# A change to a kernel

A Trainium2 kernel in Tile. Each change is traced through the code before it is run; then its result is given, and at the end why.

## The inputs

From the reference program:

~~~python
D_MODEL = 2048
BATCH = 1
SEQ = 256
DEPTH = 2
GRID_W = 64
CTX_LEN = 256
D_MIX = D_MODEL
D_CONV = D_MIX // 4
D_ATTN = D_MIX // 2
D_POOL = D_MIX // 4
N_HEADS = 8
V_DIM = D_ATTN // N_HEADS
QK_DIM = V_DIM // 2
ATTN_SCALE = QK_DIM ** -0.5
Q_BLOCK = 128
CONV_W = 3
POOL_WINDOWS = (2, 4, 8, 16)
N_POOL_GROUPS = 4
POOL_GROUP = D_POOL // N_POOL_GROUPS
ROPE_THETA = 10000.0
LN_EPS = 1e-5
RMS_EPS = 1e-5
DEEPNORM_ALPHA = (2 * DEPTH) ** 0.25
DEEPNORM_BETA = (8 * DEPTH) ** -0.25
SPLIT_SIZES = (D_CONV, D_CONV, D_CONV, D_CONV, D_ATTN, D_ATTN, D_ATTN, D_ATTN, D_POOL, D_POOL)
SPLIT_POINTS = tuple(int(s) for s in np.cumsum(SPLIT_SIZES)[:-1])
D_IN = sum(SPLIT_SIZES)
ATT_K_OFF = 4 * D_CONV + D_ATTN
ATT_V_END = 4 * D_CONV + 3 * D_ATTN
DEPTH_2 = 1
HEAD_DIM = 128
N_HEADS_MOBA = D_MODEL // (2 * HEAD_DIM)
N_HEADS_FOX = D_MODEL // (2 * HEAD_DIM)
MOBA_WIDTH = N_HEADS_MOBA * HEAD_DIM
FOX_WIDTH = N_HEADS_FOX * HEAD_DIM
MOBA_BLOCK = 256
MOBA_TOPK = 3
def setup_inputs(seed=0):
    out = dict(first_inputs(seed))
    for name, value in second_inputs(seed + 1).items():
        if name != "x":
            out[name + "_2"] = value
    return out
def setup_inputs(seed=0):
    import zlib
    import numpy as np
    out = dict(_drawn_inputs(seed))
    spreads = {}
    factors = {'ctx': 2.933,
     'b_mod': 5.718,
     'lam_q1': 8.0,
     'lam_k1': 8.0,
     'lam_q2': 8.0,
     'lam_k2': 8.0,
     'subln_g': 8.0,
     'pool_scale': 8.0,
     'norm_mix_g_2': 5.645,
     'norm_mlp_g_2': 3.241,
     'norm_final_g_2': 2.764}
    for name, (base, spread) in spreads.items():
        noise = np.random.default_rng([zlib.crc32(name.encode()), seed]).standard_normal(out[name].shape)
        drawn = base * np.exp(spread * noise) if base else spread * noise
        out[name] = __import__('jax').numpy.asarray(drawn.astype(out[name].dtype))
    for name, factor in factors.items():
        out[name] = (out[name] * factor).astype(out[name].dtype)
    return out
~~~

## The kernel

This version passes the check below. Parts that the changes do not touch are left out, as marked.

~~~python
import math
from collections import deque
from contextlib import ExitStack
import numpy as np
import concourse.bass as bass
import concourse.tile as tile
from concourse import mybir
from concourse.masks import make_identity
from concourse._compat import with_exitstack
F32 = mybir.dt.float32
F32R = mybir.dt.float32r
AF = mybir.ActivationFunctionType
ALU = mybir.AluOpType
AX = mybir.AxisListType
PSUM = bass.MemoryType.PSUM
P = 128
D = 2048
KT = D // P
T = 256
NH = 8
ALPHA = 4.0 ** 0.25
LN_EPS = 1e-5
RMS_EPS = 1e-5
RMS_EPS_2 = 1e-6
QK_SCALE = 64.0 ** -0.5
HD_SCALE = 128.0 ** -0.5
LAM_INIT = [0.8 - 0.6 * math.exp(-0.3 * l) for l in range(2)]
WINDOWS = (2, 4, 8, 16)
NEG = -1.0e30
SWAP16 = [(i + 16) % 32 for i in range(32)]
CHUNK = 2
JS = 1
N_SIDE = (3, 6, 2, 2)
LOOKAHEAD = 2
SM = {}
_o = 0
for _n, _w in (("c", 32), ("bm", 64), ("cw", 24), ("sg", 2), ("ps", 8), ("lng", 16), ("lnb", 16),
               ("nmg", 16), ("nlg", 16), ("bf", 1)):
    SM[_n] = (_o, _o + _w)
    _o += _w
SM_W = _o
CS = {}
_o = 0
for _n, _w in (("sel2", 2), ("rc", 256), ("rs", 256), ("al", 512), ("fm", 512), ("hs", 1024)):
    CS[_n] = (_o, _o + _w)
    _o += _w
CS_W = _o
CS_1 = CS["al"][0]
@with_exitstack
def tile_two_blocks(ctx: ExitStack, tc: tile.TileContext, a: dict, out: bass.AP):
    nc = tc.nc
    pool = lambda name, bufs, **kw: ctx.enter_context(tc.tile_pool(name=name, bufs=bufs, **kw))
    cst = pool("cst", 1)
    p_wr = pool("wr", 3)
    p_wh = pool("wh", 3)
    p_wl = pool("wl", 3)
    p_ah = pool("ah", 4)
    p_al = pool("al", 4)
    p32 = pool("p32", 20)
    p_pp = pool("pp", 4)
# ... lines 61 to 67 left out
    ps_ax = pool("psax", 3, space=PSUM)
    dram = pool("dram", 1, space=bass.MemoryType.DRAM)
    mm = nc.tensor.matmul
    V, S, G = nc.vector, nc.scalar, nc.gpsimd
    def t32():
        return p32.tile([P, 512], F32, tag="p32", name="p32")
    def tmp(w=512):
        return p_tmp.tile([P, 512], F32, tag="tmp", name="tmp")[:, :w]
    def acc():
        return ps_mm.tile([P, 512], F32, tag="mm", name="acc")
    def aux():
        return ps_ax.tile([P, 512], F32, tag="ax", name="aux")
    def qs_tile():
        return p_qs.tile([P, 544], F32, tag="qs", name="qs")
    def small(w):
        return p_sm.tile([P, 16], F32, tag="small", name="small", bufs=24)[:, :w]
    sm = cst.tile([P, SM_W], F32, name="sm")
    S.dma_start(sm, a["sm"])
    cs = cst.tile([P, CS_1], F32, name="cs")
    S.dma_start(cs, a["cs"][:, :CS_1])
    def smc(n, i=0, w=1):
        return sm[:, SM[n][0] + i:SM[n][0] + i + w]
    def csc(n):
        return cs[:, CS[n][0]:CS[n][1]]
    ident = cst.tile([P, P], F32, name="ident")
    make_identity(nc, ident)
    mhalf = cst.tile([P, 16], F32, name="mhalf")
    G.memset(mhalf, -0.5)
    def rsqrt(v):
        r = small(v.shape[-1])
        G.tensor_tensor(r, v, mhalf[:, :v.shape[-1]], op=ALU.pow)
        return r
    lvt = tmp()
    lv = lvt.rearrange("p (a b c d) -> p a b c d", a=2, b=2, c=2)
    S.dma_start(lvt, bass.AP(tensor=a["lam"].tensor, offset=a["lam"].offset, ap=[[0, P], [1, 512]]))
    lp = tmp(256).rearrange("p (c d) -> p c d", d=64)
    V.tensor_mul(lp.rearrange("p (a b) d -> p a b d", a=2), lv[:, :, :, 0], lv[:, :, :, 1])
    ls = small(4)
    V.reduce_sum(ls, lp, axis=AX.X)
    le = small(4)
    S.activation(le, ls, AF.Exp)
    lam = cst.tile([P, 2], F32, name="lam")
    for l in range(2):
        V.tensor_sub(lam[:, l:l + 1], le[:, 2 * l:2 * l + 1], le[:, 2 * l + 1:2 * l + 2])
        V.tensor_scalar(lam[:, l:l + 1], lam[:, l:l + 1], LAM_INIT[l], None, op0=ALU.add)
    sgs = cst.tile([P, 2], F32, name="sgs")
    for l in range(2):
        V.tensor_scalar(sgs[:, l:l + 1], smc("sg", l), 1.0 - LAM_INIT[l], None, op0=ALU.mult)
    cc2 = cst.tile([P, KT, 2], F32, name="cc2")
    S.activation(cc2, smc("c", 0, 32).rearrange("p (k s) -> p k s", s=2), AF.Silu)
    csil = p_pp.tile([P, 512], F32, tag="pp", name="csil").rearrange("p (k m) -> p k m", m=32)
    G.memset(csil, 0.0)
    V.tensor_copy(csil[:, :, 0:2], cc2)
    ones = cst.tile([P, 32], F32, name="ones")
    G.memset(ones, 1.0)
    stream = deque()
    ready = deque()
    deferred = []
    def w_ap(name):
        n, *i = name
        return a[n][i[0]] if i else a[n]
    def entries(name, col0, ncols, korder, fn=None, nk=CHUNK):
        w = w_ap(name)
        return [(w, k0, nk, col0, ncols, fn and fn(k0)) for k0 in korder]
    def plan(*args):
        stream.extend(entries(*args))
    def weave(main, side, n_main, n_side):
        side, due = deque(side), 0
        for e in main:
            stream.append(e)
            due += n_side
            while due >= n_main:
                due -= n_main
                if side:
                    stream.append(side.popleft())
        return list(side)
    def fetch():
        w, k0, nk, col0, ncols, fn = stream.popleft()
        src = w[k0 * P:(k0 + nk) * P, col0:col0 + ncols].rearrange("(k p) n -> p k n", p=P)
        if fn:
            tag = fn.tag
            raw = (p_wr if tag == "raw" else p_wm).tile([P, CHUNK * 512], F32, tag=tag, name="mod")
# ... lines 150 to 154 left out
        raw = cut(p_wr.tile([P, CHUNK * 512], F32, tag="raw", name="raw"))
        nc.sync.dma_start(raw, src)
        hi = cut(p_wh.tile([P, CHUNK * 512], F32R, tag="hi", name="hi"))
        lo = cut(p_wl.tile([P, CHUNK * 512], F32R, tag="lo", name="lo"))
# ... lines 159 to 161 left out
    def fill():
        while stream and (sum(not callable(r[1]) for r in ready) < LOOKAHEAD):
            fn = stream[0][5]
            if fn and sum(callable(r[1]) and r[1].tag == fn.tag for r in ready) >= 2:
                break
            fetch()
    def side():
        fill()
        while ready and callable(ready[0][1]):
            raw, fn = ready.popleft()
            fn(raw)
            fill()
        for d in list(deferred):
            d[0] -= 1
            if d[0] <= 0:
                deferred.remove(d)
                d[1]()
    def wget():
        side()
        r = ready.popleft()
        fill()
        return r
    bgq = deque()
    def bg(n=1):
        while n and bgq:
            try:
                next(bgq[0])
                n -= 1
            except StopIteration:
                bgq.popleft()
    pace = [1, 0]
    def bg_step():
        pace[1] += 1
        if pace[1] >= pace[0]:
            pace[1] = 0
            bg()
    def drain(gen=None):
        while bgq and (gen is None or gen in bgq):
            bg()
    def later(gen):
        bgq.append(gen)
        return gen
    K16 = list(range(0, KT, CHUNK))
    def mm3(ps, lh, ll, rh, rl, start, stop):
        mm(ps, lh, rh, start=start, stop=False)
        mm(ps, lh, rl, start=False, stop=False)
        mm(ps, ll, rh, start=False, stop=stop)
    def lin_b(act, tok, consume, ncols=512, korder=K16, mid=None):
        ntok = tok.stop - tok.start
        nb = [(b * P, min(P, ncols - b * P)) for b in range((ncols + P - 1) // P)]
        ps = [acc() for _ in nb]
        for k0 in korder:
            hi, lo = wget()
            last = k0 == korder[-1]
            for (c, w), p in zip(nb, ps):
                for kk in range(CHUNK):
                    ah, al = act[k0 + kk]
                    mm3(p[:w, :ntok], hi[:, kk, c:c + w], lo[:, kk, c:c + w], ah[:, tok], al[:, tok],
                        k0 == korder[0] and kk == 0, last and kk == CHUNK - 1)
                if last:
                    consume(c // P, p[:w, :ntok])
            side()
            bg_step()
            if mid:
                mid(k0)
    def lin_a(act, tiles, consume, korder=K16, mid=None):
        ps = [acc() for _ in tiles]
        for k0 in korder:
            hi, lo = wget()
            last = k0 == korder[-1]
            nk, n = hi.shape[1:]
            for i, t in enumerate(tiles):
                for kk in range(nk):
                    ah, al = act[k0 + kk]
                    mm3(ps[i][:, :n], ah[:, t * P:(t + 1) * P], al[:, t * P:(t + 1) * P], hi[:, kk], lo[:, kk],
                        k0 == korder[0] and kk == 0, last and kk == nk - 1)
                if last:
                    consume(i, ps[i][:, :n])
            side()
            bg_step()
            if mid:
                mid(k0)
    class Act:
        def __init__(self, n, w):
            self.w, self.per = w, 2048 // w
            self.t = [(p_ah.tile([P, 2048], F32R, tag="ah", name="ah"), p_al.tile([P, 2048], F32R, tag="al", name="al"))
                      for _ in range(n // self.per)]
        def __getitem__(self, kt):
            j = (kt % self.per) * self.w
            return tuple(t[:, j:j + self.w] for t in self.t[kt // self.per])
        def block(self, kt, n, sl):
            j = (kt % self.per) * self.w
            return tuple(t[:, j:j + n * self.w].rearrange("p (k t) -> p k t", t=self.w)[:, :, sl]
                         for t in self.t[kt // self.per])
    new_act = Act
    def split(dst, src):
        h, lo = dst
        S.copy(h, src)
        V.tensor_sub(lo, src, h)
    scol = [cst.tile([P, KT, 2, 2], F32, name=f"scol{l}") for l in range(2)]
    grow = [dram.tile([2, D], F32, name=f"grow{l}") for l in range(2)]
    def set_cols(l, which, kt, n, ps):
        bias = smc("bm", l * 32 + which * KT + kt, n)[:, :, None].to_broadcast([P, n, 2])
        V.scalar_tensor_tensor(scol[l][:, kt:kt + n, :, which], ps[:, 0:2 * n].rearrange("p (b s) -> p b s", s=2),
                               float(which), bias, op0=ALU.add, op1=ALU.add)
    def mod_first(which, kt, n):
        st = {}
        ncols = n * P
        nk = CHUNK * 512 // ncols
        order = list(range(0, KT, nk))
        def fn(k0):
            def step(raw):
                if k0 == 0:
                    st["ps"] = aux()
                ps = st["ps"]
                for kk in range(nk):
                    k = k0 + kk
                    j = k % 4
                    mm(ps[32 * j:32 * j + 32, :ncols], csil[:, k, :], raw[:, kk, :], start=k < 4, stop=k >= KT - 4)
                if k0 == order[-1]:
                    r = tmp()
                    S.copy(r[:, :ncols], ps[:, :ncols])
                    st["r"] = r
                    deferred.append([2, finish])
            step.tag = ("mod", "raw")[k0 // nk % 2]
            return step
        def finish():
            ps = aux()
            for b in range(n):
                mm(ps[:, 2 * b:2 * b + 2], st["r"][:, b * P:(b + 1) * P], csc("sel2"), start=True, stop=True)
            set_cols(0, which, kt, n, ps)
        return entries(("w_mod", 0), which * D + kt * P, ncols, order, fn, nk)
    def mod_side(l, nt, streams=(0, 1), wait=5):
        st = {}
        def fn(k0):
            def step(raw):
                if k0 == 0:
                    for s in streams:
                        st[s] = p_ma.tile([P, 512], F32, tag=f"ma{s}", name=f"ma{s}")
                for kk in range(CHUNK):
                    k = k0 + kk
                    for s in streams:
                        if k == 0:
                            V.tensor_scalar(st[s], raw[:, kk, :], cc2[:, k, s:s + 1], None, op0=ALU.mult)
                        else:
                            V.scalar_tensor_tensor(st[s], raw[:, kk, :], cc2[:, k, s:s + 1], st[s], op0=ALU.mult,
                                                   op1=ALU.add)
                if k0 == K16[-1]:
                    deferred.append([wait, cols if nt < 8 else gate])
            step.tag = "mod"
            return step
        def cols():
            ps = aux()
            for b in range(4):
                for s in streams:
                    mm(ps[:, 2 * b + s:2 * b + s + 1], st[s][:, b * P:(b + 1) * P], ones[:, 0:1], start=True, stop=True)
            set_cols(l, nt // 4, nt % 4 * 4, 4, ps)
        def gate():
            o = (nt - 8) * 512
            br = tmp()
            S.dma_start(br[:64], bass.AP(tensor=a["b_mod"].tensor, offset=a["b_mod"].offset + l * 3 * D + 2 * D + o,
                                         ap=[[0, 64], [1, 512]]))
            ps = aux()
            for s in streams:
                mm(ps[32 * s:32 * s + 32, :], ones, st[s], start=True, stop=True)
            for s in streams:
                V.tensor_add(br[32 * s:32 * s + 32], ps[32 * s:32 * s + 32, :], br[32 * s:32 * s + 32])
                S.dma_start(grow[l][s:s + 1, o:o + 512], br[32 * s:32 * s + 1])
        return entries(("w_mod", l), nt * 512, 512, K16, fn)
    O = dict(cu=0, cb=512, cc=1024, cg=1536, q=2048, k=3072, v=4096, ag=5120, pu=6144, pg=6656)
    L_FIRST = [("v", 0), ("k", 0), ("q", 0), ("ag", 0), ("cu", 0)]
    L_REST = [("cc", 0), ("v", 1), ("k", 1), ("q", 1), ("ag", 1), ("cb", 0), ("cg", 0), ("pu", 0), ("pg", 0)]
    NTS = [nt for j in range(4) for nt in (j, 4 + j)]
    GROUPS = [(0, 2), (2, 2), (4, 4), (8, 4), (12, 4)]
    def layer_entries(l, names):
        return [e for n, g in names for e in entries(("w_in", l), O[n] + 512 * g, 512, K16)]
    BLOCKS = [(0, 512), (512, 512), (1024, 512), (1536, 256), (1792, 256)]
    KB = {512: K16, 256: list(range(0, KT, 2 * CHUNK))}
    def block_entries(name):
        return [e for c0, n in BLOCKS for e in entries(name, c0, n, KB[n], nk=CHUNK * 512 // n)]
    side0 = [e for nt in range(8, 12) for e in mod_side(0, nt)]
    side1 = [e for nt in NTS for e in mod_side(1, nt)]
    side2 = [e for nt in range(8, 12) for e in mod_side(1, nt, (1,))]
    srcs = [("ctx", 0), ("ctx", 1), ("x", 0), ("x", 1)]
    hT = new_act(KT, 512)
    def xload(kt, n):
        pcs = []
        for name, i in srcs:
            t = qs_tile()[:, :512]
            nc.sync.dma_start(t[:, :n * P], a[name][i * P:(i + 1) * P, kt * P:(kt + n) * P])
            pcs.append(t)
        return pcs
    def modulate(kt, pcs, b):
        ps = aux()
        for i in range(4):
            nc.tensor.transpose(ps[:, i * P:(i + 1) * P], pcs[i][:, b * P:(b + 1) * P], ident)
        f = tmp()
        for s in range(2):
            V.tensor_scalar(f[:, s * T:(s + 1) * T], ps[:, s * T:(s + 1) * T],
                            scol[0][:, kt + b, s, 1:2], scol[0][:, kt + b, s, 0:1], op0=ALU.mult, op1=ALU.add)
        split(hT[kt + b], f)
    ALL, CTX, X = slice(0, 512), slice(0, 256), slice(256, 512)
    def layer(l, hT):
        both = l == 0
        NT = 512 if both else 256
        ns = 2 if both else 1
        qs = ALL if both else X
        Y = {}
        st = {}
        def y_tile(i):
            if both:
                Y[i] = t32()
            else:
                if i % 2 == 0:
                    st["y", i // 2] = t32()
                Y[i] = st["y", i // 2][:, (i % 2) * T:(i % 2 + 1) * T]
            return Y[i]
        def pair(name, i):
            if both:
                return t32()
            if i % 2 == 0:
                st[name, i // 2] = t32()
            return st[name, i // 2][:, (i % 2) * T:(i % 2 + 1) * T]
        def rope(t):
            s, m = tmp(T), tmp(T)
            V.stream_shuffle(s, t, SWAP16)
            V.tensor_mul(s, s, csc("rs"))
            G.tensor_mul(m, t, csc("rc"))
            V.tensor_add(t, m, s)
        vt, kt_, qt_ = {}, {}, {}
        def do_v(g):
            def c(i, ps):
                vt[i, g] = t32()
                S.copy(vt[i, g], ps)
            lin_a(hT, [0, 1, 2, 3], c)
        def do_k(g):
            def c(b, ps):
                t = kt_[4 * g + b] = t32()
                S.copy(t, ps)
                rope(t[:, X])
            lin_b(hT, ALL, c)
        def do_q(g):
            def c(b, ps):
                t = qt_[4 * g + b] = pair("q", 4 * g + b)
                S.copy(t, ps)
                rope(t[:, X] if both else t)
            lin_b(hT, qs, c)
        def do_ag(g):
            def c(b, ps):
                S.activation(y_tile(4 + 4 * g + b), ps, AF.Silu)
            lin_b(hT, qs, c)
        def sh(t):
            return t.rearrange("p (s t) -> p s t", s=ns)
        def do_cu(_):
            def c(b, ps):
                S.copy(y_tile(b), ps)
            lin_b(hT, qs, c)
        def do_cc(_):
            def c(b, ps):
                v = tmp(NT)
                V.tensor_mul(v, ps, Y[b])
                w = lambda i: smc("cw", l * 12 + b * 3 + i)
                S.activation(Y[b], v, AF.Copy, scale=w(1))
                y3, v3 = sh(Y[b]), sh(v)
                V.scalar_tensor_tensor(y3[:, :, 1:], v3[:, :, :T - 1], w(0), y3[:, :, 1:], op0=ALU.mult, op1=ALU.add)
                V.scalar_tensor_tensor(y3[:, :, :T - 1], v3[:, :, 1:], w(2), y3[:, :, :T - 1], op0=ALU.mult,
                                       op1=ALU.add)
            lin_b(hT, qs, c)
        def do_cb(_):
            def c(b, ps):
                V.tensor_mul(Y[b], ps, Y[b])
            lin_b(hT, qs, c)
        def do_cg(_):
            def c(b, ps):
                s = tmp(NT)
                S.activation(s, ps, AF.Silu)
                G.tensor_mul(Y[b], Y[b], s)
            lin_b(hT, qs, c)
        def do_pu(_):
            pw = p_at.tile([P, 512], F32, tag="aT", name="pw", bufs=5).rearrange("p (g d) -> p g d", g=4)
            S.dma_start(pw, a["pool_w"][l].rearrange("g c d -> c g d"))
            PADW = 272
            def c(b, ps):
                u = qs_tile().rearrange("p (s t) -> p s t", s=2)[:, :ns]
                G.memset(u[:, :, 0:8], 0.0)
                G.memset(u[:, :, 264:272], 0.0)
                S.copy(u[:, :, 8:264], sh(ps))
                w = WINDOWS[b]
                cur, d, valid = u, 1, 0
                while d < w:
                    nx = qs_tile().rearrange("p (s t) -> p s t", s=2)[:, :ns]
                    valid += d
                    V.tensor_add(nx[:, :, valid:], cur[:, :, valid:], cur[:, :, valid - d:PADW - d])
                    cur, d = nx, 2 * d
                o = 8 + w // 2 - 1
                ic = tmp(T)
                S.dma_start(ic, bass.AP(tensor=a["invc"].tensor, offset=a["invc"].offset + b * T,
                                        ap=[[0, P], [1, T]]))
                dd = tmp(NT)
                V.tensor_mul(sh(dd), cur[:, :, o:o + T], ic[:, None, :].to_broadcast([P, ns, T]))
                V.tensor_sub(sh(dd), sh(dd), u[:, :, 8:264])
                def finish(y=y_tile(12 + b)):
                    pp = aux()
                    mm(pp[:, :NT], pw[:, b, :], dd, start=True, stop=True)
                    S.activation(y, pp[:, :NT], AF.Copy, scale=smc("ps", l * 4 + b))
                deferred.append([3 + b, finish])
            lin_b(hT, qs, c)
        def do_pg(_):
            def c(b, ps):
                s = tmp(NT)
                S.activation(s, ps, AF.Silu)
                G.tensor_mul(Y[12 + b], Y[12 + b], s)
            lin_b(hT, qs, c)
        JOBS = [(0, 0, 256), (128, 1, 256), (256, 2, 512), (384, 3, 512)] if both else [(0, 0, 512), (128, 1, 512)]
        NJ = len(JOBS)
        def parts(h):
# ... lines 478 to 480 left out
            L, H = slice(0, 64), slice(64, P)
# ... lines 482 to 489 left out
        def scores(h, qk, job):
# ... lines 491 to 503 left out
            for i in range(2):
                t = p_pp.tile([P, 512], F32, tag="pp", name="pp")[:, :nk]
# ... lines 506 to 514 left out
        def transp(job, e):
            nk = job[2]
            p = aux()
            for kt in range(nk // P):
                nc.tensor.transpose(p[:, kt * P:(kt + 1) * P], e[:, kt * P:(kt + 1) * P], ident)
            t = p_at.tile([P, 512], F32, tag="aT", name="aT", bufs=5)
            S.copy(t[:, :nk], p[:, :nk])
            return t
# ... lines 523 to 539 left out
        def outputs(h, at):
            p = aux()
            for o in range(NJ):
                nc.tensor.transpose(p[:, o * P:(o + 1) * P], at[:, o * P:(o + 1) * P], ident)
            V.scalar_tensor_tensor(Y[4 + h], p[:, :NJ * P], sgs[:, l:l + 1], Y[4 + h], op0=ALU.mult, op1=ALU.mult)
# ... lines 545 to 568 left out
        def products_first():
# ... lines 570 to 575 left out
            for j, (kt, n) in enumerate(GROUPS):
# ... lines 577 to 580 left out
                for m, (name, g) in enumerate(L_FIRST):
                    def c(i, ps):
                        if j == 0:
                            t = parts[name, i] = t32()
                            S.copy(t, ps)
                            return
                        t = parts[name, i]
                        V.tensor_add(t, ps, t)
                        if nxt:
                            return
                        if name == "v":
                            vt[i, g] = t
                        elif name == "ag":
                            Y[4 + i] = t
                            S.activation(t, t, AF.Silu)
                        elif name == "cu":
                            Y[i] = t
                        else:
                            (kt_ if name == "k" else qt_)[i] = t
                            rope(t[:, X])
                    def mid(k0):
                        if nxt and (m, k0) == ((3, kt) if n == 2 else (4, kt)):
                            for b in range(nxt[1]):
                                modulate(nxt[0], pcs, b)
                    if name == "v":
                        lin_a(hT, [0, 1, 2, 3], c, korder=korder, mid=mid)
                    else:
                        lin_b(hT, ALL, c, korder=korder, mid=mid)
                    if name == "q" and not nxt:
                        later(attention(range(4)))
        if both:
            products_first()
        for name, g in (L_REST if both else L_FIRST + L_REST):
            if not both and name == "k":
                pace[0] = 2
            if (name, g) == ("q", 1):
# ... lines 617 to 623 left out
    def mix_out(l, Y, resid):
        both = l == 0
        y = new_act(16, 512 if both else 256)
        for k in range(KT):
            split(y[k], Y[k])
        tiles = [0, 1, 2, 3] if both else [0, 1]
        z = {}
        stats = [p_sm.tile([P, len(BLOCKS), 6], F32, tag="bn", name="bn", bufs=4) for _ in tiles]
        for m, (c0, n) in enumerate(BLOCKS):
            nt, o = divmod(c0, 512)
            if o == 0:
                gate = {st: row(grow[l], st * D + nt * 512) for st in ((0, 1) if both else (1,))}
                for i in tiles:
                    z[i, nt] = t32()
                    G.dma_start(z[i, nt], resid(i, nt))
            def c(i, ps):
                g = gate[i // 2 if both else 1][:, o:o + n]
                x = z[i, nt][:, o:o + n]
                t = tmp(n)
                V.tensor_mul(t, ps, g)
                V.scalar_tensor_tensor(x, x, ALPHA, t, op0=ALU.mult, op1=ALU.add)
                V.bn_stats(stats[i][:, m, :], x)
            lin_a(y, tiles, c, korder=KB[n])
        return z, stats
    def ln_coef(stats):
        n = len(stats)
        mv = small(2 * n).rearrange("p (i c) -> p i c", c=2)
        for i in range(n):
            V.bn_aggr(mv[:, i, :], stats[i].rearrange("p a b -> p (a b)"))
        v, nb = small(n), small(n)
        V.tensor_scalar(v, mv[:, :, 1], LN_EPS, None, op0=ALU.add)
        r = rsqrt(v)
        V.scalar_tensor_tensor(nb, mv[:, :, 0], -1.0, r, op0=ALU.mult, op1=ALU.mult)
        return [(mv[:, i, 0:1], r[:, i:i + 1], nb[:, i:i + 1]) for i in range(n)]
    def row(src, off, t=None):
        if t is None:
            t = p_pp.tile([P, 512], F32, tag="pp", name="row")
        G.dma_start(t, bass.AP(tensor=src.tensor, offset=src.offset + off, ap=[[0, P], [1, 512]]))
        return t
    def rows(src, off=0):
        return [row(src, off + nt * 512, t32()) for nt in range(4)]
    stream.extend(mod_first(1, *GROUPS[0]) + mod_first(0, *GROUPS[0]))
    for j, (kt, n) in enumerate(GROUPS):
        w = [e for name, g in L_FIRST for e in entries(("w_in", 0), O[name] + 512 * g, 512, range(kt, kt + n, CHUNK))]
        if j + 1 < len(GROUPS):
            kt, n = GROUPS[j + 1]
            m = mod_side(0, kt // 4, wait=2) if j >= JS else mod_first(0, kt, n)
            m += mod_first(1, kt, n)
            rest = weave(w, m, 1, N_SIDE[j])
            assert not rest
        else:
            side0 = weave(w, side0, 1, 1)
    rest = weave(layer_entries(0, L_REST) + block_entries(("w_out", 0)), side0 + side1, 1, 1)
    assert not rest
    rest = weave(layer_entries(1, L_FIRST + L_REST), side2, 3, 1)
    assert not rest
    stream.extend(block_entries(("w_out", 1)))
    Y = layer(0, hT)
    ins = [a["ctx"], a["ctx"], a["x"], a["x"]]
    z, stats = mix_out(0, Y, lambda i, nt: ins[i][(i % 2) * P:(i % 2 + 1) * P, nt * 512:(nt + 1) * 512])
    fs = cst.tile([P, KT, 2], F32, name="fs")
    fb = cst.tile([P, KT, 2], F32, name="fb")
    bc = lambda n: smc(n, 0, 16)[:, :, None].to_broadcast([P, KT, 2])
    V.tensor_mul(fs, scol[1][:, :, :, 1], bc("lng"))
    V.tensor_mul(fb, scol[1][:, :, :, 1], bc("lnb"))
    V.tensor_add(fb, fb, scol[1][:, :, :, 0])
    x1 = dram.tile([T, D], F32, name="x1")
    hT = new_act(KT, 512)
    coef = ln_coef(stats)
    def next_layer():
        for nt in range(4):
            for i, (m, r, nb) in enumerate(coef):
                if i % 2:
                    S.activation(z[i, nt], z[i, nt], AF.Identity, scale=r, bias=nb)
                else:
                    V.tensor_scalar(z[i, nt], z[i, nt], r, nb, op0=ALU.mult, op1=ALU.add)
            for b in range(4):
                kt = 4 * nt + b
                ps = aux()
                for i in range(4):
                    nc.tensor.transpose(ps[:, i * P:(i + 1) * P], z[i, nt][:, b * P:(b + 1) * P], ident)
                f = tmp()
                S.activation(f[:, CTX], ps[:, CTX], AF.Identity, scale=fs[:, kt, 0:1], bias=fb[:, kt, 0:1])
                V.tensor_scalar(f[:, X], ps[:, X], fs[:, kt, 1:2], fb[:, kt, 1:2], op0=ALU.mult, op1=ALU.add)
                split(hT[kt], f)
                if b % 2:
# ... lines 710 to 718 left out
    Y = layer(1, hT)
# ... lines 720 to 745 left out
    def square_sum(x, ss, i, m):
        S.activation(tmp(x.shape[-1]), x, AF.Square, accum_out=ss[:, 5 * i + m:5 * i + m + 1])
    def rms(ss):
        s1, v = small(2), small(2)
        V.reduce_sum(s1, ss.rearrange("p (i c) -> p i c", c=5), axis=AX.X)
        V.tensor_scalar(v, s1, 1.0 / D, RMS_EPS_2, op0=ALU.mult, op1=ALU.add)
        r = rsqrt(v)
        return [r[:, i:i + 1] for i in range(2)]
    def norm_T(act, xs, rs, gain):
        for nt in range(4):
            n = []
            for i in range(2):
                t = t32()
                if i:
                    S.activation(t, xs[i, nt], AF.Copy, scale=rs[i])
                else:
                    V.tensor_scalar(t, xs[i, nt], rs[i], None, op0=ALU.mult)
                n.append(t)
            for b in range(4):
                kt = nt * 4 + b
                ps = aux()
                for i in range(2):
                    nc.tensor.transpose(ps[:, i * P:(i + 1) * P], n[i][:, b * P:(b + 1) * P], ident)
                h, lo = act[kt]
                S.activation(h, ps[:, :T], AF.Copy, scale=smc(gain, kt))
                V.scalar_tensor_tensor(lo, ps[:, :T], smc(gain, kt), h, op0=ALU.mult, op1=ALU.subtract)
                if b % 2:
                    yield
    x2 = z
    ss = small(10)
    G.memset(ss, 0.0)
    coef = ln_coef(stats)
    hn = new_act(KT, 256)
    by_pool = [(1, 2), (1, 3)]
    for i, nt in by_pool:
        t = x2[i, nt]
        S.activation(t, t, AF.Identity, scale=coef[i][1], bias=coef[i][2])
        G.tensor_mul(t, t, lng1[nt])
        G.tensor_add(t, t, lnb1[nt])
    for i, nt in [(0, 0), (0, 1), (0, 2), (0, 3), (1, 0), (1, 1)]:
        t = x2[i, nt]
        V.scalar_tensor_tensor(t, t, coef[i][0], lng1[nt], op0=ALU.subtract, op1=ALU.mult)
        V.scalar_tensor_tensor(t, t, coef[i][1], lnb1[nt], op0=ALU.mult, op1=ALU.add)
        square_sum(t, ss, i, nt)
    for i, nt in by_pool:
# ... lines 791 to 793 left out
    TK = slice(0, 256)
    st = {}
    def pair(name, i):
        if i % 2 == 0:
            st[name, i // 2] = t32()
        return st[name, i // 2][:, (i % 2) * T:(i % 2 + 1) * T]
    qk = {}
    vv = {}
    def do_qk(n, g):
        def c(b, ps):
            t = qk[n, 4 * g + b] = pair(n, 4 * g + b)
            if n[0] == "q":
                S.activation(t, ps, AF.Copy, scale=HD_SCALE)
            else:
                S.copy(t, ps)
        lin_b(hn, TK, c)
    def do_vv(n, g):
        def c(i, ps):
            vv[n, i, g] = qs_tile()[:, :512] if n == "va" else t32()
            S.copy(vv[n, i, g], ps)
        lin_a(hn, [0, 1], c)
    fc = cst.tile([P, T], F32, name="fc")
    fcol = cst.tile([P, 2, NH], F32, name="fcol")
    def do_f():
        def c(b, ps):
            G.memset(fc, 0.0)
            f, e, fone = tmp(T), tmp(T), tmp(T)
            V.tensor_scalar(f[:NH], ps, sm[:NH, SM["bf"][0]:SM["bf"][1]], None, op0=ALU.add)
            S.activation(e[:NH], f[:NH], AF.Abs)
            S.activation(e[:NH], e[:NH], AF.Exp, scale=-1.0)
            S.activation(e[:NH], e[:NH], AF.Ln, bias=1.0)
            V.scalar_tensor_tensor(f[:NH], f[:NH], 0.0, e[:NH], op0=ALU.min, op1=ALU.subtract)
            G.memset(fone, 1.0)
            V.tensor_tensor_scan(fc[:NH], fone[:NH], f[:NH], 0.0, op0=ALU.mult, op1=ALU.add)
            p = aux()
            for i in range(2):
                nc.tensor.transpose(p[:, i * P:(i + 1) * P], fc[:, i * P:(i + 1) * P], ident)
                S.copy(fcol[:, i, :], p[:, i * P:i * P + NH])
        lin_b(hn, TK, c, ncols=8)
    btab = {}
    for n in ("al", "fm", "hs"):
        o, e = CS[n]
        btab[n] = []
        for c0 in range(o, e, 512):
            t = qs_tile()[:, :512]
            G.dma_start(t, a["cs"][:, c0:c0 + 512])
            btab[n].append(t)
    def scores2(kind, h, i):
        q, k = qk["q" + kind, h], qk["k" + kind, h]
        nk = (i + 1) * P
        p = aux()
        mm(p[:, :nk], q[:, i * P:(i + 1) * P], k[:, 0:nk], start=True, stop=True)
        e = p_pp.tile([P, 512], F32, tag="pp", name="pp")[:, :nk]
        if kind == "a":
            slope = 2.0 ** (-8.0 * (h + 1) / NH)
            V.scalar_tensor_tensor(e, btab["al"][0][:, i * T:i * T + nk], slope, p[:, :nk], op0=ALU.mult, op1=ALU.add)
        else:
            cp = aux()
            mm(cp[:, :nk], btab["hs"][h // 4][:, (h % 4) * P:(h % 4 + 1) * P], fc[:, 0:nk], start=True, stop=True)
            V.scalar_tensor_tensor(e, btab["fm"][0][:, i * T:i * T + nk], fcol[:, i, h:h + 1], p[:, :nk],
                                   op0=ALU.add, op1=ALU.add)
            V.tensor_add(e, e, cp[:, :nk])
        mx, s, r = small(1), small(1), small(1)
        V.reduce_max(mx, e, axis=AX.X)
        V.tensor_scalar(mx, mx, -1.0, None, op0=ALU.mult)
        S.activation(e, e, AF.Exp, bias=mx, accum_out=s)
        V.reciprocal(r, s)
        V.tensor_scalar(e, e, r, None, op0=ALU.mult)
        return e
    def transp2(e0, e1):
        p = aux()
        nc.tensor.transpose(p[:, 0:P], e0, ident)
        for kt in range(2):
            nc.tensor.transpose(p[:, P + kt * P:P + (kt + 1) * P], e1[:, kt * P:(kt + 1) * P], ident)
        t = p_at.tile([P, 512], F32, tag="aT", name="aT", bufs=5)
        S.copy(t[:, :3 * P], p[:, :3 * P])
        return t
    def values2(kind, h, t, dst):
        g, hc = divmod(h, 4)
        vs = [vv["v" + kind, i, g][:, hc * P:(hc + 1) * P] for i in range(2)]
        p = aux()
        mm(p[:, 0:T], vs[0], t[:, 0:T], start=True, stop=False)
        mm(p[:, P:T], vs[1], t[:, T:T + P], start=False, stop=True)
        split(dst[h], p[:, :T])
    def attention2(kind, dst):
        es, aT = {}, {}
        for n in range(NH + 2):
            if n < NH:
                es[n] = [scores2(kind, n, i) for i in range(2)]
            yield
            if 0 <= n - 2:
                values2(kind, n - 2, aT.pop(n - 2), dst)
            if 0 <= n - 1 < NH:
                aT[n - 1] = transp2(*es.pop(n - 1))
            yield
    aA = aB = None
    for n, g in ORDER2:
        if n == "f":
# ... lines 892 to 905 left out
        def c(b, ps):
            sga[4 * j + b] = t = pair("sga", 4 * j + b)
            S.activation(t, ps, AF.Sigmoid)
        lin_b(hn, TK, c)
    for j in range(4):
        def c(b, ps):
            V.tensor_mul(sga[4 * j + b], ps, sga[4 * j + b])
# ... lines 913 to 915 left out
    for j in range(4):
        sgb = {}
        def c(b, ps):
            sgb[b] = pair("sgb", b)
            S.activation(sgb[b], ps, AF.Sigmoid)
        lin_b(hn, TK, c)
        def c(b, ps):
            t = sgb[b]
            V.tensor_mul(t, ps, t)
            G.tensor_add(t, t, sga[4 * j + b])
            split(mg[4 * j + b], t)
        lin_b(aB, TK, c, korder=K8)
    ss = small(10)
    for m, (c0, n) in enumerate(BLOCKS):
        def c(i, ps):
            t = x2[i, c0 // 512][:, c0 % 512:c0 % 512 + n]
            V.tensor_add(t, ps, t)
            square_sum(t, ss, i, m)
        lin_a(mg, [0, 1], c, korder=KB[n])
    hm = new_act(KT, 256)
    later(norm_T(hm, x2, rms(ss), "nlg"))
    bg(2)
    nfg = rows(a["norm_final_g_2"])
    ss = small(10)
    for q in range(4):
        u = new_act(16, 256)
        for j in range(4):
            def c(b, ps):
                t = tmp(T)
                S.activation(t, ps, AF.Relu)
                G.tensor_mul(t, t, t)
                split(u[4 * j + b], t)
            lin_b(hm, TK, c)
        for m, (c0, n) in enumerate(BLOCKS if q == 3 else [(512 * j, 512) for j in range(4)]):
            def c(i, ps):
                nt, o = divmod(c0, 512)
                t = x2[i, nt][:, o:o + n]
                V.tensor_add(t, ps, t)
                if q == 3:
                    square_sum(t, ss, i, m)
                    (V if nt == 3 else G).tensor_mul(t, t, nfg[nt][:, o:o + n])
            lin_a(u, [0, 1], c, korder=KB[n])
    for i, r in enumerate(rms(ss)):
        for nt in range(4):
            t = x2[i, nt]
            if nt % 2:
                S.activation(t, t, AF.Copy, scale=r)
            else:
                V.tensor_scalar(t, t, r, None, op0=ALU.mult)
            nc.sync.dma_start(out[i * P:(i + 1) * P, nt * 512:(nt + 1) * 512], t)
def _constants():
    cs = np.zeros((P, CS_W), np.float32)
    def put(n, v):
        cs[:, CS[n][0]:CS[n][1]] = v.reshape(P, -1)
    p = np.arange(P)
    put("sel2", (p[:, None] % 32 == np.arange(2)[None, :]).astype(np.float32))
    n = 16
    inv = (np.float32(10000.0) ** (-np.arange(n, dtype=np.float32) / np.float32(n))).astype(np.float32)
    pos = np.arange(T)
    row, col = (pos // 64).astype(np.float32), (pos % 64).astype(np.float32)
    j = p % 16
    ang = np.where(((p % 64) // 32 == 0)[:, None], row[None, :], col[None, :]).astype(np.float32) * inv[j][:, None]
    put("rc", np.cos(ang.astype(np.float64)).astype(np.float32))
    sgn = np.where((p % 32) // 16 == 0, -1.0, 1.0)[:, None]
    put("rs", (sgn * np.sin(ang.astype(np.float64))).astype(np.float32))
    q = np.arange(T)
    dist = (q[:, None] - q[None, :]).astype(np.float32)
    al = np.where(dist >= 0, -np.abs(dist), NEG).astype(np.float32)
    fm = np.where(dist >= 0, 0.0, NEG).astype(np.float32)
    put("al", al.reshape(2, P, T).transpose(1, 0, 2))
    put("fm", fm.reshape(2, P, T).transpose(1, 0, 2))
    hs = np.zeros((P, NH, P), np.float32)
    for h in range(NH):
        hs[h, h, :] = -1.0
    put("hs", hs)
    invc = np.zeros((4, T), np.float32)
    for i, w in enumerate(WINDOWS):
        lo, hi = np.clip(q - w // 2, 0, T), np.clip(q + w - w // 2, 0, T)
        invc[i] = 1.0 / (hi - lo).astype(np.float32)
    return cs, invc
_BIG = ["ctx", "w_mod", "b_mod", "w_in", "pool_w", "w_out", "ln_g", "ln_b", "w_in_2", "w_proj_a_2", "w_proj_b_2",
        "w_out_2", "w_up_2", "w_down_2", "norm_final_g_2"]
def _layout(i):
    arr = {n: np.ascontiguousarray(i[n]) for n in _BIG}
    arr["x"] = np.ascontiguousarray(i["x"][0])
    arr["ctx"] = np.ascontiguousarray(i["ctx"][0])
    sm = np.zeros((P, SM_W), np.float32)
    def put(n, v):
        sm[:, SM[n][0]:SM[n][1]] = v.reshape(P, -1)
    cols = lambda v: np.asarray(v).reshape(-1, P).T
    put("c", np.stack([cols(i["c_ctx"]), cols(i["c"][0])], axis=2))
    put("bm", np.concatenate([cols(i["b_mod"][l][:2 * D]) for l in range(2)], axis=1))
    put("cw", np.stack([np.asarray(i["conv_w"][l]).reshape(3, 4, P).transpose(2, 1, 0) for l in range(2)], axis=1))
    put("sg", np.asarray(i["subln_g"]).T)
    put("ps", np.stack([cols(i["pool_scale"][l]) for l in range(2)], axis=1))
    put("lng", cols(i["ln_g"][0]))
    put("lnb", cols(i["ln_b"][0]))
    put("nmg", cols(i["norm_mix_g_2"]))
    put("nlg", cols(i["norm_mlp_g_2"]))
    sm[:NH, SM["bf"][0]] = i["b_forget_2"]
    arr["sm"] = sm
    arr["lam"] = np.ascontiguousarray(np.stack([np.stack([i["lam_q1"][l], i["lam_k1"][l], i["lam_q2"][l],
                                                          i["lam_k2"][l]]) for l in range(2)]))
    arr["cs"], arr["invc"] = _constants()
    return arr
def kernel(**inputs):
# ... lines 1022 to 1026 left out
    for name, v in arr.items():
        arrays[f"in_{name}_dram"] = v
        args[name] = nc.dram_tensor(f"in_{name}_dram", v.shape, mybir.dt.from_np(v.dtype), kind="ExternalInput").ap()
    out = nc.dram_tensor("out_0_dram", (T, D), F32, kind="ExternalOutput").ap()
# ... lines 1031 to 1035 left out
~~~

## The check

Each version is built for the chip and then run in the instruction-level simulator with its race detector on. The run must end, and the outputs must be finite and agree with the reference within bounds. A version can fail by a data race, a semaphore race, a deadlock, NaN or inf, wrong values, a read of memory that it has not written, or a refusal by the build. The simulator fills memory that was never written with NaN and refuses most reads of bytes that still belong to an earlier tile. Tile gives a tile its slot at its first write; tiles of one tag take their slots in the order in which the code first writes them, while other ready work may be reordered; a deadlock over slots is found when the kernel is built.

## Change 1, to the kernel above

~~~diff
--- before.py
+++ after.py
@@ -29,8 +29,7 @@
 NEG = -1.0e30
 SWAP16 = [(i + 16) % 32 for i in range(32)]
 CHUNK = 2
-JS = 1
-N_SIDE = (3, 6, 2, 2)
+N_SIDE = (12, 24, 8, 8)
 LOOKAHEAD = 2
 SM = {}
 _o = 0
@@ -41,7 +40,7 @@
 SM_W = _o
 CS = {}
 _o = 0
-for _n, _w in (("sel2", 2), ("rc", 256), ("rs", 256), ("al", 512), ("fm", 512), ("hs", 1024)):
+for _n, _w in (("rc", 256), ("rs", 256), ("al", 512), ("fm", 512)):
     CS[_n] = (_o, _o + _w)
     _o += _w
 CS_W = _o
@@ -260,10 +259,11 @@
         V.tensor_sub(lo, src, h)
     scol = [cst.tile([P, KT, 2, 2], F32, name=f"scol{l}") for l in range(2)]
     grow = [dram.tile([2, D], F32, name=f"grow{l}") for l in range(2)]
-    def set_cols(l, which, kt, n, ps):
+    cols_set = set()
+    def set_cols(l, which, kt, n, sums):
+        cols_set.update((l, which, k) for k in range(kt, kt + n))
         bias = smc("bm", l * 32 + which * KT + kt, n)[:, :, None].to_broadcast([P, n, 2])
-        V.scalar_tensor_tensor(scol[l][:, kt:kt + n, :, which], ps[:, 0:2 * n].rearrange("p (b s) -> p b s", s=2),
-                               float(which), bias, op0=ALU.add, op1=ALU.add)
+        V.scalar_tensor_tensor(scol[l][:, kt:kt + n, :, which], sums, float(which), bias, op0=ALU.add, op1=ALU.add)
     def mod_first(which, kt, n):
         st = {}
         ncols = n * P
@@ -288,8 +288,10 @@
         def finish():
             ps = aux()
             for b in range(n):
-                mm(ps[:, 2 * b:2 * b + 2], st["r"][:, b * P:(b + 1) * P], csc("sel2"), start=True, stop=True)
-            set_cols(0, which, kt, n, ps)
+                nc.tensor.transpose(ps[:, b * P:(b + 1) * P], st["r"][:, b * P:(b + 1) * P], ident)
+            sums = small(2 * n).rearrange("p (b s) -> p b s", s=2)
+            V.reduce_sum(sums, ps[:, :n * P].rearrange("p (b j s) -> p b s j", b=n, j=4)[:, :, :2, :], axis=AX.X)
+            set_cols(0, which, kt, n, sums)
         return entries(("w_mod", 0), which * D + kt * P, ncols, order, fn, nk)
     def mod_side(l, nt, streams=(0, 1), wait=5):
         st = {}
@@ -312,10 +314,16 @@
             return step
         def cols():
             ps = aux()
-            for b in range(4):
-                for s in streams:
-                    mm(ps[:, 2 * b + s:2 * b + s + 1], st[s][:, b * P:(b + 1) * P], ones[:, 0:1], start=True, stop=True)
-            set_cols(l, nt // 4, nt % 4 * 4, 4, ps)
+            for s in streams:
+                mm(ps[32 * s:32 * s + 32, :], ones, st[s], start=True, stop=True)
+            r = st[0][:64]
+            S.copy(r, ps[:64])
+            def finish():
+                pt = aux()[:, :256].rearrange("p (b r) -> p b r", b=4)
+                for b in range(4):
+                    nc.tensor.transpose(pt[:, b, :], r[:, b * P:(b + 1) * P], ident[:64, :64])
+                set_cols(l, nt // 4, nt % 4 * 4, 4, pt.rearrange("p b (s t) -> p b s t", s=2)[:, :, :, 0])
+            deferred.append([2, finish])
         def gate():
             o = (nt - 8) * 512
             br = tmp()
@@ -352,6 +360,7 @@
             pcs.append(t)
         return pcs
     def modulate(kt, pcs, b):
+        assert (0, 0, kt + b) in cols_set and (0, 1, kt + b) in cols_set
         ps = aux()
         for i in range(4):
             nc.tensor.transpose(ps[:, i * P:(i + 1) * P], pcs[i][:, b * P:(b + 1) * P], ident)
@@ -666,10 +675,12 @@
     for j, (kt, n) in enumerate(GROUPS):
         w = [e for name, g in L_FIRST for e in entries(("w_in", 0), O[name] + 512 * g, 512, range(kt, kt + n, CHUNK))]
         if j + 1 < len(GROUPS):
-            kt, n = GROUPS[j + 1]
-            m = mod_side(0, kt // 4, wait=2) if j >= JS else mod_first(0, kt, n)
-            m += mod_first(1, kt, n)
-            rest = weave(w, m, 1, N_SIDE[j])
+            if n == 4:
+                m0, m1 = mod_side(0, GROUPS[j + 1][0] // 4, wait=2), mod_first(1, *GROUPS[j + 1])
+                m = m0[:2] + [e for p in zip(m0[2:], m1) for e in p] + m1[6:]
+            else:
+                m = mod_first(0, *GROUPS[j + 1]) + mod_first(1, *GROUPS[j + 1])
+            rest = weave(w, m, 4, N_SIDE[j])
             assert not rest
         else:
             side0 = weave(w, side0, 1, 1)
@@ -681,6 +692,7 @@
     Y = layer(0, hT)
     ins = [a["ctx"], a["ctx"], a["x"], a["x"]]
     z, stats = mix_out(0, Y, lambda i, nt: ins[i][(i % 2) * P:(i % 2 + 1) * P, nt * 512:(nt + 1) * 512])
+    assert len(cols_set) == 4 * KT
     fs = cst.tile([P, KT, 2], F32, name="fs")
     fb = cst.tile([P, KT, 2], F32, name="fb")
     bc = lambda n: smc(n, 0, 16)[:, :, None].to_broadcast([P, KT, 2])
@@ -814,6 +826,7 @@
         lin_a(hn, [0, 1], c)
     fc = cst.tile([P, T], F32, name="fc")
     fcol = cst.tile([P, 2, NH], F32, name="fcol")
+    frow = []
     def do_f():
         def c(b, ps):
             G.memset(fc, 0.0)
@@ -825,19 +838,24 @@
             V.scalar_tensor_tensor(f[:NH], f[:NH], 0.0, e[:NH], op0=ALU.min, op1=ALU.subtract)
             G.memset(fone, 1.0)
             V.tensor_tensor_scan(fc[:NH], fone[:NH], f[:NH], 0.0, op0=ALU.mult, op1=ALU.add)
+            fd = dram.tile([NH, T], F32, name="fd")
+            G.dma_start(fd, fc[:NH])
+            for j in range(NH // 2):
+                t = qs_tile()[:, :512]
+                G.dma_start(t, bass.AP(tensor=fd.tensor, offset=fd.offset + j * 512, ap=[[0, P], [1, 512]]))
+                frow.append(t)
+            deferred.append([7, columns])
+        def columns():
             p = aux()
             for i in range(2):
                 nc.tensor.transpose(p[:, i * P:(i + 1) * P], fc[:, i * P:(i + 1) * P], ident)
                 S.copy(fcol[:, i, :], p[:, i * P:i * P + NH])
         lin_b(hn, TK, c, ncols=8)
     btab = {}
-    for n in ("al", "fm", "hs"):
+    for n in ("al", "fm"):
         o, e = CS[n]
-        btab[n] = []
-        for c0 in range(o, e, 512):
-            t = qs_tile()[:, :512]
-            G.dma_start(t, a["cs"][:, c0:c0 + 512])
-            btab[n].append(t)
+        btab[n] = qs_tile()[:, :512]
+        G.dma_start(btab[n], a["cs"][:, o:e])
     def scores2(kind, h, i):
         q, k = qk["q" + kind, h], qk["k" + kind, h]
         nk = (i + 1) * P
@@ -846,13 +864,11 @@
         e = p_pp.tile([P, 512], F32, tag="pp", name="pp")[:, :nk]
         if kind == "a":
             slope = 2.0 ** (-8.0 * (h + 1) / NH)
-            V.scalar_tensor_tensor(e, btab["al"][0][:, i * T:i * T + nk], slope, p[:, :nk], op0=ALU.mult, op1=ALU.add)
+            V.scalar_tensor_tensor(e, btab["al"][:, i * T:i * T + nk], slope, p[:, :nk], op0=ALU.mult, op1=ALU.add)
         else:
-            cp = aux()
-            mm(cp[:, :nk], btab["hs"][h // 4][:, (h % 4) * P:(h % 4 + 1) * P], fc[:, 0:nk], start=True, stop=True)
-            V.scalar_tensor_tensor(e, btab["fm"][0][:, i * T:i * T + nk], fcol[:, i, h:h + 1], p[:, :nk],
+            V.scalar_tensor_tensor(e, btab["fm"][:, i * T:i * T + nk], fcol[:, i, h:h + 1], p[:, :nk],
                                    op0=ALU.add, op1=ALU.add)
-            V.tensor_add(e, e, cp[:, :nk])
+            V.tensor_sub(e, e, frow[h // 2][:, h % 2 * T:h % 2 * T + nk])
         mx, s, r = small(1), small(1), small(1)
         V.reduce_max(mx, e, axis=AX.X)
         V.tensor_scalar(mx, mx, -1.0, None, op0=ALU.mult)
@@ -968,7 +984,6 @@
     def put(n, v):
         cs[:, CS[n][0]:CS[n][1]] = v.reshape(P, -1)
     p = np.arange(P)
-    put("sel2", (p[:, None] % 32 == np.arange(2)[None, :]).astype(np.float32))
     n = 16
     inv = (np.float32(10000.0) ** (-np.arange(n, dtype=np.float32) / np.float32(n))).astype(np.float32)
     pos = np.arange(T)
@@ -984,10 +999,6 @@
     fm = np.where(dist >= 0, 0.0, NEG).astype(np.float32)
     put("al", al.reshape(2, P, T).transpose(1, 0, 2))
     put("fm", fm.reshape(2, P, T).transpose(1, 0, 2))
-    hs = np.zeros((P, NH, P), np.float32)
-    for h in range(NH):
-        hs[h, h, :] = -1.0
-    put("hs", hs)
     invc = np.zeros((4, T), np.float32)
     for i, w in enumerate(WINDOWS):
         lo, hi = np.clip(q - w // 2, 0, T), np.clip(q + w - w // 2, 0, T)
~~~

### Trace

1. The diff, hunk by hunk.
 - `JS` goes; `N_SIDE` becomes quarters (12, 24, 8, 8).
 - Table `cs` loses `sel2` and `hs`; `CS_1` falls from 514 to 512.
 - `set_cols` takes a `[P, n, 2]` operand and records Python keys.
 - `mod_first.finish` transposes into an aux bank, then reduces into a `small` tile.
 - `mod_side.cols` does two ones-matmuls, a copy into `st[0][:64]`, and a second deferred `finish` with four transposes in another aux tile.
 - `modulate` and the code after `mix_out` gain asserts.
 - The weave for groups changes.
 - `do_f` adds DRAM tile `fd` and four `qs` tiles `frow`; `columns` is deferred by 7.
 - `btab` holds two `qs` tiles instead of four; `scores2` subtracts `frow`.
 - `_constants` drops two tables.

2. Table offsets. `rc` is 0:256, `rs` 256:512, `al` 512:1024, `fm` 1024:1536. `cs` loads `[:, :512]`, which holds `rc` and `rs`. `al` and `fm` are 512 wide, so `a["cs"][:, o:e]` fits each `[:, :512]` tile. `_constants` fills exactly these names. No printed line still reads `sel2` or `hs`.

3. `mod_first.finish`. Are all 128 rows of `st["r"]` written? Matmuls go to `ps[32*j:32*j+32]` for j = 0..3, since k runs 0..15, and `S.copy(r[:, :ncols], ps[:, :ncols])` copies them all. After the transpose, column 32j+s holds stream s of part j. The view `"p (b j s) -> p b s j"` with j=4 gives s=32, cut to `:2`: `[P, n, 2, 4]`, reduced over j to `[P, n, 2]`. `small(2n)` is at most 8 of 16 wide. VectorE may read PSUM with one tensor input, and the output is fp32 in SBUF. The sum equals what the selector matmul gave.

4. `cols`. `ones` is `[P, 32]`, so rows 0..31 hold stream 0's sums and 32..63 stream 1's. The two matmuls write different quadrants of one bank; by the Trainium skill's PSUM page a start clears bits only over the quadrants written, so neither disturbs the other. `S.copy(r, ps[:64])` overwrites `st[0]` after the matmul that reads it; that is a tracked access to one tile, and the copy also needs the matmul's output. Each transpose takes `[64, 128]` with `ident[:64, :64]` to `[128, 64]`; four fill 256 columns, or 1 KiB, within a bank. Column t=0 of each s is the right sum. Does any caller lack stream 0? `side2` uses `(1,)`, but only for nt 8..11, which take `gate`. Closed.

5. Weave totals. j=0: w has 5, m has 4+4=8, slots 3×5=15. j=1: `ncols` 512 gives 8+8=16, slots 6×5=30. j=2: n is 4 before any reassignment, w has 10, m is 2+12+2=16, slots 20. j=3 likewise. `assert not rest` holds each time.

6. Is each column set before `modulate`? `mid` runs after both `side()` calls of its chunk.
 - j=0: the last `mod_first(1)` step runs in the side after w2 (2→1); the wget at w3 reaches 0 and calls `finish`; `mid` fires at m=3. In time.
 - j=1: sides 6, 6, 4 after w0, w1, w2. Same arithmetic, in time.
 - j=2: m0's last step is side index 12, after w6. That side takes `cols` to 1, the wget at w7 calls it and appends `finish` at 2. The loop walks a copy, so it is not decremented there. w7's side gives 1, w8's wget calls it. m1's last step is index 15, after w7: 1, then 0 at w8. `mid` is at (4, kt), which is w8, after both. In time with no chunk to spare.
 - j=3 repeats j=2 with columns 12..15.

7. Final assert. Layer 0 gives 16 keys per `which`: groups 0:2, 2:4, 4:8 by `mod_first`, 8:12 and 12:16 by `mod_side(0, 2)` and `(0, 3)`; `which`=1 is all `mod_first`. Layer 1 gives 8×4=32. Sum 64 = 4·KT. Timing: side0 has 32−10=22 left, plus 64 is 86 sides over 72+24+8=104 mains. The last finishes 7 side calls later, and 18 mains remain with two calls each. Met.

8. `ma0` lifetime grows from 5 to 7 side calls. In the 1:1 weave the next `mod_side` starts two calls later and lasts 16 calls, so the overlap is between the same two tiles as before. The added `finish` needs only `r` and an aux slot, neither of which hangs on the next accumulation. Aux order at j=2 is m1's sum, `cols`, `pt`, then m1's `finish`; the first is freed by its copy to `r`. No cycle appears.

9. `frow`. `fc[:NH]` goes to `fd` `[8, 256]`; `offset + j*512` reads heads 2j and 2j+1; `h % 2 * T` picks the head. Who orders the load after the store? Both touch tile `fd`, and the semaphores are generated from tracked accesses; `row(grow[l], ...)` uses the same construction of address. The Trainium skill's DMA page says queue order would not suffice, so this dependence is essential. Old value: `hs` = −1 gave −F_k added; now F_k is subtracted. Same sign. The source is a broadcast, which a DMA may repeat.

10. `qs` slots. Before, `btab` 4 plus `va` 4 could be live; now `btab` 2, `frow` 4, `va` 4 make 10. The pool's size is in left-out lines, and so is `ORDER2`. With `va` ahead of `f`, later `frow` loads can wait for the first attention to free `va`, and `scores2("a")` does not need `frow`. With `f` ahead of `va` and only 8 slots, a cycle could form. The printed lines do not settle it.

11. `columns` deferred by 7. Each `lin_b` of 8 chunks makes 16 side calls, so one product after `f` runs it. Would the second attention be traced earlier? It needs `qb` and `kb`; its start and the place of `f` are left out. One later product closes it. The transpose reads full `fc`, zeroed by `G.memset` and then scanned in rows 0..7, so no unwritten bytes.

12. Weighing: columns, shapes and asserts all hold by count. The riskiest new accesses are the four `frow` tiles, ordered by the tracked tile `fd`, and `fcol`, written at the latest one product after `f`. A slot deadlock remains possible only through unseen lines. The forecast is a pass.

Verdict before the run: it passes the check (chance of passing: 77 in 100).

### Result

The version passed the check.

## Why change 1 passed

A near version read memory that it had not written, or went out of bounds:

~~~text
RuntimeError: Attempt to read data for sbuf tensor scol0_139 (id: 19) accessed memory that's uninitialized
~~~

From that version to this one:

~~~diff
--- before.py
+++ after.py
@@ -30,5 +30,4 @@
 SWAP16 = [(i + 16) % 32 for i in range(32)]
 CHUNK = 2
-JS = 1
 N_SIDE = (12, 24, 8, 8)
 LOOKAHEAD = 2
@@ -261,5 +260,7 @@
     scol = [cst.tile([P, KT, 2, 2], F32, name=f"scol{l}") for l in range(2)]
     grow = [dram.tile([2, D], F32, name=f"grow{l}") for l in range(2)]
+    cols_set = set()
     def set_cols(l, which, kt, n, sums):
+        cols_set.update((l, which, k) for k in range(kt, kt + n))
         bias = smc("bm", l * 32 + which * KT + kt, n)[:, :, None].to_broadcast([P, n, 2])
         V.scalar_tensor_tensor(scol[l][:, kt:kt + n, :, which], sums, float(which), bias, op0=ALU.add, op1=ALU.add)
@@ -360,4 +361,5 @@
         return pcs
     def modulate(kt, pcs, b):
+        assert (0, 0, kt + b) in cols_set and (0, 1, kt + b) in cols_set
         ps = aux()
         for i in range(4):
@@ -674,6 +676,7 @@
         w = [e for name, g in L_FIRST for e in entries(("w_in", 0), O[name] + 512 * g, 512, range(kt, kt + n, CHUNK))]
         if j + 1 < len(GROUPS):
-            if j >= JS:
-                m = [e for p in zip(mod_side(0, GROUPS[j + 1][0] // 4, wait=2), mod_first(1, *GROUPS[j + 1])) for e in p]
+            if n == 4:
+                m0, m1 = mod_side(0, GROUPS[j + 1][0] // 4, wait=2), mod_first(1, *GROUPS[j + 1])
+                m = m0[:2] + [e for p in zip(m0[2:], m1) for e in p] + m1[6:]
             else:
                 m = mod_first(0, *GROUPS[j + 1]) + mod_first(1, *GROUPS[j + 1])
@@ -690,4 +693,5 @@
     ins = [a["ctx"], a["ctx"], a["x"], a["x"]]
     z, stats = mix_out(0, Y, lambda i, nt: ins[i][(i % 2) * P:(i % 2 + 1) * P, nt * 512:(nt + 1) * 512])
+    assert len(cols_set) == 4 * KT
     fs = cst.tile([P, KT, 2], F32, name="fs")
     fb = cst.tile([P, KT, 2], F32, name="fb")
~~~

The tightest place is the second delay in `cols`: its `finish`, deferred by 2, now writes `scol[0]`, while `modulate` reads those columns at a fixed chunk.

Near version: with `JS = 1`, pass j=1 zips `mod_side` with `mod_first(1, ...)`. `mod_side`'s last step has index 14. With batches of 6, 6 and 4, it runs after w2. That side leaves `cols` at 1, and w3's `wget` calls it and appends `finish` at 2. w3's later side leaves 1, and `mid` at `(3, kt)` modulates column 4 before `set_cols` is traced. Pass j=2 has the same fault: index 14 falls after w7 and `mid` is at w8. The message names `scol0` as uninitialized. Column 4 as the first read is likely; the message gives no column.

This version sends j=1 through `mod_first` for both halves (`if n == 4` is false). For j=2 and 3, `m0[:2] + ...` puts the last `mod_side` step at index 12, after w6, so `finish` runs in w8's `wget`. The asserts in `modulate` guard the same order at build time.

The deciding rule comes from the code and the message: a read traced before its write gets no dependency on that write.

The trace in hindsight. Step 6 decided it: it found index 12 after w6, `finish` in w8's `wget`, and `mid` in w8. Recounting gives the same for j=0 to 3, and 64 keys and 86 sides over 104 mains in step 7. 

Step 8's "the same two tiles as before" holds by count, 7 calls against 2 and 18; that the longer overlap blocks nothing rests also on the `ma` pool size, which is left out. Steps 10 and 11 rested on the unprinted `qs` pool size and `ORDER2`. The pass settles that no slot cycle arises from `frow` and that `fcol` is written before the second attention reads it. It settles nothing on a chip, where this version was not run.

To carry over. When a change adds a second deferred stage before a write, count `side()` calls from the last producing step to the first reader in every pass, including passes with fewer chunks, since a read traced before its write is not ordered after it.
